# A change to a kernel

A Trainium2 kernel in raw Bass. Each change is traced through the code before it is run; then its result is given, and at the end why.

## The inputs

From the reference program:

~~~python
D_MODEL = 1024
BATCH = 1
SEQ = 512
DEPTH = 1
HEAD_DIM = 64
N_HEADS_A = 8
N_HEADS_B = 8
N_HEADS = N_HEADS_A + N_HEADS_B
D_A = N_HEADS_A * HEAD_DIM
D_B = N_HEADS_B * HEAD_DIM
D_MIX = D_A + D_B
N_IDX_HEADS = 4
IDX_DIM = 64
TOPK_MAX = 256
DIL_PATTERNS = ((128, 1), (512, 4), (2048, 16))
BLOCK = 128
N_BUCKETS = 32
MAX_DISTANCE = 128
EPS = 1e-6
SPLITS = (D_A, D_A, D_A, D_A, N_IDX_HEADS * IDX_DIM, IDX_DIM, N_IDX_HEADS, D_B, D_B, D_B, D_B)
D_IN = sum(SPLITS)
N_HEADS_2 = 8
N_KV = 2
GROUP = N_HEADS_2 // N_KV
ROT_DIM = HEAD_DIM // 4
ROPE_THETA = 500000.0
CMP_BLOCK = 32
CMP_STRIDE = 16
CMP_HIDDEN = 4 * HEAD_DIM
SEL_BLOCK = 64
SEL_TOPK = 16
WINDOW = 512
Q_BLOCK = 128
N_NSA_BRANCHES = 3
ATTN_WIDTH = N_HEADS_2 * HEAD_DIM
KV_WIDTH = N_KV * HEAD_DIM
POOL_WIDTH = 512
POOL_WINDOWS = (2, 4, 8, 16)
POOL_GROUP = POOL_WIDTH // len(POOL_WINDOWS)
D_FF = 4 * D_MODEL
IN_WIDTH = sum(IN_SIZES)
NEG_INF = -1e30
FORCE_SCORE = 1e4
_drawn_inputs = setup_inputs
def setup_inputs(seed=0):
    out = dict(first_inputs(seed))
    for name, value in second_inputs(seed + 1).items():
        if name != "x":
            out[name + "_2"] = value
    return out
def setup_inputs(seed=0):
    import zlib
    import numpy as np
    out = dict(_drawn_inputs(seed))
    spreads = {}
    factors = {'norm_gain': 5.57,
     'rel_bias': 6.114,
     'q_norm_a': 8.0,
     'k_norm_a': 8.0,
     'q_norm_b': 8.0,
     'k_norm_b': 8.0,
     'cmp_pe_k_2': 64.0,
     'cmp_pe_v_2': 64.0,
     'norm_mix_2': 8.0,
     'cmp_k_w1_2': 8.0,
     'cmp_k_w2_2': 8.0,
     'cmp_v_w1_2': 8.0,
     'cmp_v_w2_2': 8.0,
     'w_branch_attn_2': 8.0,
     'pool_scale_2': 25.301,
     'norm_mlp_2': 37.083}
    for name, (base, spread) in spreads.items():
        noise = np.random.default_rng([zlib.crc32(name.encode()), seed]).standard_normal(out[name].shape)
        drawn = base * np.exp(spread * noise) if base else spread * noise
        out[name] = __import__('jax').numpy.asarray(drawn.astype(out[name].dtype))
    for name, factor in factors.items():
        out[name] = (out[name] * factor).astype(out[name].dtype)
    return out
~~~

## The kernel

This version passes the check below. Parts that the changes do not touch are left out, as marked.

~~~python
from contextlib import ExitStack
import numpy as np
import concourse.bass as bass
from concourse import mybir
F32 = mybir.dt.float32
F32R = mybir.dt.float32r
ALU = mybir.AluOpType
ACT = mybir.ActivationFunctionType
AX = mybir.AxisListType
P = 128
S = 512
D = 1024
NT = S // P
KC = D // P
HD = 64
# ... lines 16 to 36 left out
NCP = NC + 1
# ... lines 38 to 43 left out
COPIES = 16
RING = 3
SLOT = 8 * 512
UNIT = 1024
FIRST = IDX_HEADS * HD + HD + IDX_HEADS
RAW_UNITS, HI_UNITS = 5, 4
PAIR = 2 * D
PAIR_PLACES = 6
NF = DFF // P
NP = NF // 2
# ... lines 54 to 78 left out
    half = N_BUCKETS // 2
# ... lines 80 to 83 left out
    add = np.zeros((2 * NH, VEC), np.float32)
# ... lines 85 to 96 left out
def weight_units(w):
    w1, w2 = w["w_in"], w["w_in_2"]
    def rows(a, c, n, u):
# ... lines 100 to 104 left out
    def nats(a, name, c, n=512):
        return [(name, u, *rows(a, c, n, u)) for u in range(4)]
# ... lines 107 to 116 left out
def build(nc, w, out):
# ... lines 118 to 122 left out
    sums_kept = nc.dram_tensor("sums_kept", (NP, P, PAIR), F32).ap()
    x_kept = nc.dram_tensor("x_kept", (NT, P, D), F32).ap()
    copies = nc.dram_tensor("bias_copies", (COPIES, 2 * NH, VEC), F32).ap()
# ... lines 126 to 178 left out
    with ExitStack() as ctx:
        def sb(name, shape):
            return ctx.enter_context(nc.sbuf_tensor(name, shape, F32))
        def sem(name):
            return ctx.enter_context(nc.semaphore(name))
# ... lines 184 to 189 left out
        wring = sb("wring", [P, (RAW_UNITS + HI_UNITS) * UNIT + KC * S])
# ... lines 191 to 197 left out
        arena = sb("arena", [P, ARENA])
# ... lines 199 to 261 left out
        vdiag = region(G2 * 4 * HD).rearrange("p (g n) -> p g n", g=G2)
# ... lines 263 to 279 left out
        places = {"x": x_at, "hT": hT_at, "wring": wring_at, "arena": arena_at, "junk": junk_at}
# ... lines 281 to 284 left out
        h_lo = half("h_lo", KC * S, ("wring", (RAW_UNITS + HI_UNITS) * UNIT))
# ... lines 286 to 320 left out
        u_lo = [half(f"u_lo{n}", UNIT, ("wring", UNIT * n)) for n in range(RAW_UNITS)]
        u_hi = [half(f"u_hi{n}", UNIT, ("wring", UNIT * (RAW_UNITS + n))) for n in range(HI_UNITS)]
        branch_at = [2 * SLOT + UNIT * n for n in range(5)]
        br_lo = [half(f"br_lo{n}", UNIT, ("wring", branch_at[n])) for n in range(3)]
        br_hi = [half(f"br_hi{n}", UNIT, ("wring", branch_at[3 + n])) for n in range(2)]
# ... lines 326 to 356 left out
        w2o_lo = [half(f"w2o_lo{n}", SLOT, ("wring", SLOT * n)) for n in range(2)]
        m_hi = [half(f"m_hi{k}", S, ("arena", 2 * SLOT + S * k if k < 6 else 26720 + S * (k - 6))) for k in range(KC)]
        m_lo = [half(f"m_lo{k}", S, ("arena", ga_at + S * k)) for k in range(KC)]
        unit_at = [16384, 18528, 18528 + 2 * D]
        unit_at.append(uT_at)
        w_hi = [half(f"w_hi{n}", D, ("arena", at)) for n, at in enumerate(unit_at)]
        w_lo = [half(f"w_lo{n}", D, ("arena", at + D)) for n, at in enumerate(unit_at)]
        ring3 = lambda m: m % 3 if m else 3
        s_hi = [half(f"s_hi{n}", PAIR, ("arena", at)) for n, at in enumerate((20576, 16384, 18528, 22624))]
        s_lo = [half(f"s_lo{n}", PAIR, ("wring", PAIR * n)) for n in range(PAIR_PLACES)]
        f_at = (("arena", 26720), ("hT", 0), ("hT", 2 * D), ("arena", 24672), ("arena", 27744))
        f_low_at = (("wring", 12288), ("hT", D), ("hT", 3 * D), ("arena", 24672 + D), ("junk", 0))
        f_hi = [half(f"f_hi{n}", D, at) for n, at in enumerate(f_at)]
        f_lo = [half(f"f_lo{n}", D, at) for n, at in enumerate(f_low_at)]
        f_sum = [wring[:, 12288:12288 + D], hT[:, D:2 * D], hT[:, 3 * D:4 * D], arena[:, 24672 + D:24672 + 2 * D], junk[:, 0:D]]
        f_place = lambda m: 4 if m == 1 else m % 4
        pair_place = lambda m: (m + 2) % PAIR_PLACES
        pair_raw = lambda m: wring[:, PAIR * pair_place(m):PAIR * (pair_place(m) + 1)]
        sum_raw = [(wring[:, SLOT + PAIR * n:SLOT + PAIR * n + D], wring[:, SLOT + PAIR * n + D:SLOT + PAIR * (n + 1)]) for n in range(2)]
        sum_raw += [(junk[:, 0:D], arena[:, 27744:27744 + D])]
        f1_at = (2 * SLOT, 2 * SLOT + PAIR, 0, PAIR)
        def f1_half(h):
# ... lines 379 to 385 stand in the diff
            at = 256 if i == 1 else 0
            return bank[2 + u % 2][:, at:at + (i + 1) * P]
        def score_of2(u):
            i = steps2[u][0]
            at = 256 if i <= 1 and u % 4 >= 2 else 0
            return bank[2 + u % 2][:, at:at + (i + 1) * P]
        ident = consts[:, C_ID:C_ID + P]
        strip0 = consts[:, C_STRIP:C_STRIP + S]
        ss = stats[:, 0:12]
        rs = stats[:, 12:24]
        wi = stats[:, 88:104].rearrange("p (i h) -> p i h", i=NT)
        wiT = region(S, zT_at + 4 * S)[HD:HD + IDX_HEADS, :]
        diag = [region(P, zT_at + P * i) for i in range(NT)]
        ones = region(P, zT_at + P * NT)
        rs_row = [xflat[:, at0 + 2560:at0 + 2944], stats[:, 284:412]]
        assert at0 + 2944 == NT * D
        top8 = stats[:, 104:112]
        squares_sum = stats[:, 24:56]
        head_norm = stats[:, 56:88]
        den = stats[:, 112:112 + NS]
        negm = stats[:, 176:176 + NS]
        gr = stats[:, 240:248]
        cm = stats[:, 248:280]
        cden = stats[:, 280:312]
        ssf = stats[:, 112:120]
        first_half = stats[:, 120:124]
        rsf = stats[:, 316:320]
        den2 = stats[:, 320:320 + NS]
        rope_tmp = [junk[:, 256 * n:256 * n + 256] for n in range(4)]
        x_tile_in = [sem(f"x_tile_in{i}") for i in range(NT)]
        x_in = sem("x_in")
        consts_in = sem("consts_in")
# ... lines 418 to 424 stand in the diff
        ki_scaled = sem("ki_scaled")
        ki_hi_done = sem("ki_hi_done")
        ki_lo_done = sem("ki_lo_done")
        z_done = sem("z_done")
        gb_done = sem("gb_done")
        small_in = sem("small_in")
        table_in = sem("table_in")
        small2_in = sem("small2_in")
        ckv_in = [sem(f"ckv_in{m}") for m in range(2)]
        gfin_in = sem("gfin_in")
        w_in = [sem(f"w_in{r}") for r in range(RING)]
        vec_full = sem("vec_full")
        vec_done = sem("vec_done")
        vec_out = sem("vec_out")
        strips_b_in = sem("strips_b_in")
        strips_a_in = [sem(f"strips_a_in{c}") for c in range(4)]
        strip0_in = sem("strip0_in")
        wo_in = [sem(f"wo_in{n}") for n in range(4)]
        ss_done = sem("ss_done")
        diag_done = sem("diag_done")
        sq_done = sem("sq_done")
# ... lines 446 to 450 left out
        r_full = sem("r_full")
        r_free = sem("r_free")
        rel_full = sem("rel_full")
        rel_taken = sem("rel_taken")
        rel_free = sem("rel_free")
        summed_done = sem("summed_done")
        head_root_done = sem("head_root_done")
        head_inv_done = sem("head_inv_done")
        headed_done = sem("headed_done")
        qk_hi_done = sem("qk_hi_done")
        mixed_hi_done = sem("mixed_hi_done")
        mixed_lo_done = sem("mixed_lo_done")
        masks_done = sem("masks_done")
        combo_done = sem("combo_done")
        s_full = sem("s_full")
        l_done = sem("l_done")
        e_done = sem("e_done")
        pv_done = sem("pv_done")
        o_free = sem("o_free")
        side_full = sem("side_full")
        side_free = sem("side_free")
# ... lines 472 to 478 stand in the diff
        pool_chain = sem("pool_chain")
        cs_full = sem("cs_full")
        cl_done = sem("cl_done")
        ce_done = sem("ce_done")
        cp_done = sem("cp_done")
        co_full = sem("co_full")
        co_free = sem("co_free")
        mix_done = sem("mix_done")
        unit_in = [sem(f"unit_in{n}") for n in range(RAW_UNITS)]
        branch_in = [sem(f"branch_in{n}") for n in range(3)]
        nat_used = sem("nat_used")
        u_hi_done = sem("u_hi_done")
        u_lo_done = sem("u_lo_done")
        br_hi_done = sem("br_hi_done")
        br_lo_done = sem("br_lo_done")
        wo_hi_done = sem("wo_hi_done")
        wo_lo_done = sem("wo_lo_done")
        w2o_hi_done = sem("w2o_hi_done")
        w2o_lo_done = sem("w2o_lo_done")
        m_hi_done = sem("m_hi_done")
        m_lo_done = sem("m_lo_done")
# ... lines 500 to 513 left out
        scaled = sem("scaled")
        pt_hi_done = sem("pt_hi_done")
        lo_rows_done = sem("lo_rows_done")
        turned_done = sem("turned_done")
        h_lo_done = sem("h_lo_done")
        h_hi_done = sem("h_hi_done")
        w_hi_done = sem("w_hi_done")
        w_lo_done = sem("w_lo_done")
        pair_used = sem("pair_used")
        w_summed = sem("w_summed")
        sums_out = [sem(f"sums_out{n}") for n in range(2)]
        side_sum_done = sem("side_sum_done")
        side_diff_done = sem("side_diff_done")
        s_hi_done = sem("s_hi_done")
        f_hi_done = sem("f_hi_done")
        f_lo_done = sem("f_lo_done")
        p_full = sem("p_full")
        added = sem("added")
        inverse_done = sem("inverse_done")
        relu_done = sem("relu_done")
        dve_step = sem("dve_step")
        y_done = sem("y_done")
# ... lines 536 to 541 stand in the diff
        def slot(name, width=512):
            s = number[name] % RING
            return wring[:, s * SLOT:(s + 1) * SLOT].rearrange("p (k n) -> p k n", n=width)
        R_BRANCH, R_OUT2, R_FF = 2 * NT, 2 * NT + 2 * KC, 4 * NT + 2 * KC
        def last_use(name):
            if name == "block2":
                return r_full, R_OUT2
            if name[:2] == "wo" or name[:3] == "w2o":
                return r_full, (R_BRANCH if name[:2] == "wo" else R_FF) - (1 if name[-1] == "0" else 0)
        def halves(name, i, c):
            return KC + 2 * NT * ("h2", "h3").index(name) + 2 * i + c
        def unit_free(u):
            name, k, _, _ = units[u]
            if name in NATS and k < 3:
                return nat_used, 3 * NATS.index(name) + k + 1
            return a_full, AT[(name, LAST_ORDER[name][3] if name in HEADED else k)] + 1
        def raw_unit(u):
            return wring[:, UNIT * (u % RAW_UNITS):UNIT * (u % RAW_UNITS) + unit_cols(u)]
        def unit_cols(u):
            width = units[u][2]
            return 2 * width if units[u][0] in NATS else KC * width
        block = ctx.enter_context(nc.Block())
        @block.sync
        def _(sp):
# ... lines 566 to 572 left out
            def load_branch(e):
# ... lines 574 to 576 left out
                for at, cols, width, view in branch[e]:
                    dst = wring[:, branch_at[e % 3] + at:branch_at[e % 3] + at + cols]
# ... lines 579 to 596 left out
            for u in range(RAW_UNITS, U2):
                load_unit(u)
                c = u - unit_of[("za", 0)]
                if c >= 0:
                    sp.wait_ge(l_done, NH * (c + 1))
                    for p in range(0, P, COPIES):
                        diagonal = bass.AP(copies.tensor, 2 * c * VEC + P - 1 - p, [[2 * NH * VEC - 1, COPIES], [VEC, 2], [1, S]])
                        sp.dma_start(strips[p:p + COPIES, 2 * c:2 * c + 2, :], diagonal).then_inc(strips_a_in[c], 16)
# ... lines 605 to 612 left out
            sp.dma_start(wo_raw(1, 0, 4), wo[:, 0:4, 512:D]).then_inc(wo_in[2], 16)
            for n, (name, parts) in enumerate(groups):
                if n >= RING:
                    done, value = last_use(groups[n - RING][0])
                    sp.wait_ge(done, value)
                if name in ("w2o0", "w2o1"):
                    sp.wait_ge(a_full, A2_END)
                for at, cols, width, view in parts:
                    sp.dma_start(slot(name, width)[:, :, at:at + cols], view).then_inc(w_in[n % RING], 16)
                if name == "wo1":
                    for u in range(U2, U2 + RAW_UNITS):
                        load_unit(u)
                    sp.wait_ge(pv_done, NS)
                    for i in range(NT):
                        sp.dma_start(x[:, i, :], w["x"][0, i * P:(i + 1) * P, :]).then_inc(x_in, 16)
                    sp.dma_start(strip0, w["consts"][:, C_STRIP:C_STRIP + S]).then_inc(strip0_in, 16)
                if name == "block2":
                    for u in range(U2 + RAW_UNITS, len(units)):
                        load_unit(u)
                        if U2 + 5 <= u < U2 + 9:
                            i = u - U2 - 5
# ... lines 634 to 640 stand in the diff
                        if U2 + 9 <= u < U2 + 15:
                            for piece in range(*{9: (0, 2), 10: (2, 4), 11: (4, 6), 12: (6, 8), 13: (8, 12), 14: (12, 16)}[u - U2]):
                                m, at = piece // 8, 512 * (piece % 8)
                                src = w[("cmp_k_w1_2", "cmp_v_w1_2")[m]]
                                sp.dma_start(ckv_raw[m][:, at:at + 512], src[:, at:at + 512]).then_inc(ckv_in[m], 16)
                    for e in range(3):
                        load_branch(e)
                if name == "w2o1":
                    sp.wait_ge(pv_done, 2 * NS)
                    sp.wait_ge(x_out, 16 * NT)
                    for i in range(NT):
                        sp.dma_start(x[:, i, :], x_kept[i]).then_inc(x_back, 16)
                    for e in range(3, KC):
                        load_branch(e)
            for h in range(4):
                sp.wait_ge(*last_use("block2" if h < 2 else "w2o0"))
                sp.dma_start(f1_half(h), f1_cols(h)).then_inc(half_in[h], 16)
            def load_pair(j):
                if j < 2:
                    sp.wait_ge(*last_use("w2o1"))
# ... lines 661 to 673 stand in the diff
            load_pair(1)
            for j in range(NP):
                if j == 0:
                    load_pair(2)
                keep_sums(j)
# ... lines 679 to 685 stand in the diff
                if m >= PAIR_PLACES:
                    sp.wait_ge(pair_used, m - PAIR_PLACES + 1)
                raw, j, done = pair_raw(m), m % NP, piece_in[pair_place(m)]
                if m < NP:
                    row = 2 * P * j
                    sp.dma_start(raw[:, 0:S], w["w_ff2_2"][row:row + P, 0:S]).then_inc(done, 16)
                    sp.dma_start(raw[:, S:2 * S], w["w_ff2_2"][row + P:row + 2 * P, S:D]).then_inc(done, 16)
                    sp.dma_start(raw[:, 2 * S:3 * S], sums_kept[j][:, 0:S]).then_inc(done, 16)
                else:
                    sp.dma_start(raw[:, S:PAIR], sums_kept[j][:, S:PAIR]).then_inc(done, 16)
                if m == NP + 4:
                    sp.dma_start(gfin, w["norm_final_2"].to_broadcast([P, D])).then_inc(gfin_in, 16)
            for order, i in enumerate((2, 3, 0, 1)):
                for n in range(2):
                    if (i, n) == (1, 1):
                        continue
                    sp.wait_ge((y_done, y_scaled)[n], order + 1)
                    sp.dma_start(out[0, i * P:(i + 1) * P, 512 * n:512 * (n + 1)], x[:, i, 512 * n:512 * (n + 1)]).then_inc(out_done, 16)
            sp.wait_ge(out_done, 32 * NT)
        def unit_arrived(eng, u):
            eng.wait_ge(unit_in[u % RAW_UNITS], 16 * sum(len(units[m][3]) for m in range(u % RAW_UNITS, u + 1, RAW_UNITS)))
# ... lines 707 to 713 left out
        def _(pe):
# ... lines 715 to 725 left out
            def three(b, weights, cols, act, rows, weights_first, start, stop):
                (w_high, w_low), (a_high, a_low) = weights, act
                for n, (wt, a) in enumerate(((w_high, a_high), (w_high, a_low), (w_low, a_high))):
                    lhs, rhs = wt[:, cols], a[:, rows]
# ... lines 730 to 761 left out
                    pe.wait_ge(u_lo_done, u + 1)
                    a_bank((name, e))
                for k in chunks:
                    last = three(bank[AT[(name, e)] % 2][0:width, :], unit(u), slice(k * width, (k + 1) * width), (h_hi, h_lo),
                                 slice(k * S, (k + 1) * S), True, k == 0, k == KC - 1)
                if chunks[-1] == KC - 1:
                    last.then_inc(a_full, 1)
            def h_transposes(name, xn, base, tiles=range(NT)):
                for i in tiles:
                    pe.wait_ge(xn_done, base - NT + i + 1)
                    for c in range(2):
                        b = t_bank((name, i, c))
                        for k in range(4):
                            last = nc.tensor.transpose(b[:, k * P:(k + 1) * P],
                                                       xn[:, i % 2, (4 * c + k) * P:(4 * c + k + 1) * P], ident)
                        last.then_inc(t_full, 1)
            def turn_heads(g, i):
                pe.wait_ge(headed_done, NT * ("kb", "qb", "ka", "qa").index(g) + i + 1)
                b = t_bank(("qk", g, i))
                for c in range(4):
                    last = nc.tensor.transpose(b[:, c * P:(c + 1) * P], raws[i][:, c * P:(c + 1) * P], ident)
                last.then_inc(t_full, 1)
# ... lines 784 to 790 stand in the diff
                if k == 0:
                    pe.wait_ge(first_hi_done, 1)
                    pe.wait_ge(h_hi_done, 1)
                    for m, width in enumerate((P, P, HD + IDX_HEADS)):
                        mm(bank[m][0:width, :], first_hi[:, 0, m * P:m * P + width], h_hi[:, 0:S], start=True, stop=False)
                    pe.wait_ge(first_lo_done, 1)
                    for m, width in enumerate((P, P, HD + IDX_HEADS)):
                        mm(bank[m][0:width, :], first_lo[:, 0, m * P:m * P + width], h_hi[:, 0:S], start=False, stop=False)
                    pe.wait_ge(h_lo_done, 1)
                    for m, width in enumerate((P, P, HD + IDX_HEADS)):
                        mm(bank[m][0:width, :], first_hi[:, 0, m * P:m * P + width], h_lo[:, 0:S], start=False, stop=False)
                    continue
                pe.wait_ge(first_lo_done, k + 1)
                pe.wait_ge(h_lo_done, k + 1)
                for m, width in enumerate((P, P, HD + IDX_HEADS)):
                    cols = slice(m * P, m * P + width)
                    last = three(bank[m][0:width, :], (first_hi[:, k, :], first_lo[:, k, :]), cols, (h_hi, h_lo),
                                 slice(k * S, (k + 1) * S), True, False, k == KC - 1)
                    if k == KC - 1:
                        last.then_inc(a_full, 1)
# ... lines 811 to 817 stand in the diff
                last = mm(b[:, i * P:(i + 1) * P], ones, diag[i], start=True, stop=True)
            last.then_inc(t_full, 1)
            rows = lambda h: slice((h % 2) * HD, (h % 2) * HD + HD)
            def index_products(i, c):
                r = 4 * (i - 1) + 2 * c
                if r == 0:
                    pe.wait_ge(vec_done, 1)
                    pe.wait_ge(qi_lo_done, 2)
                    pe.wait_ge(ki_lo_done, 1)
                else:
                    pe.wait_ge(rel_taken, r)
                for n, (q, k) in enumerate(((qi_hi, ki_hi), (qi_hi, ki_lo), (qi_lo, ki_hi))):
                    for h in range(2):
                        last = mm(bank[6 + h][:, 0:(i + 1) * P], q[rows(h), c, i * P:(i + 1) * P],
                                  k[rows(h), 0:(i + 1) * P], start=(n == 0), stop=(n == 2))
                        if n == 2:
                            last.then_inc(rel_full, 1)
            def index_weights():
                pe.wait_ge(a_free, AT[("ki", 0)] + 1)
                b = t_bank(("wi", 0))
                for i in range(NT):
# ... lines 839 to 856 left out
            def pair1(t, done):
                for n, (q, k) in enumerate(((Q_HI, K_HI), (Q_HI, K_LO), (Q_LO, K_HI))):
                    for u in (t, t + 1):
                        i, br, h = steps1[u]
                        m = "ba".index(br)
                        last = mm(score_of1(u), qk1_half[rows(h), m, h // 2, q, i * P:(i + 1) * P],
                                  qk1_half[rows(h), m, h // 2, k, 0:(i + 1) * P], start=(n == 0), stop=(n == 2))
# ... lines 864 to 1063 left out
            def pair2(t, done):
                for n, (q, k) in enumerate(((q2T_hi, kT2_hi), (q2T_hi, kT2_lo), (q2T_lo, kT2_hi))):
                    for u in (t, t + 1):
                        i, br, h = steps2[u]
                        m = G2 * "sw".index(br) + h // GROUP
                        last = mm(score_of2(u), q[rows(h), h // 2, i * P:(i + 1) * P],
                                  k[rows(h), m, 0:(i + 1) * P], start=(n == 0), stop=(n == 2))
# ... lines 1071 to 1225 left out
        def _(act):
# ... lines 1227 to 1231 left out
            def take(tile):
# ... lines 1233 to 1281 left out
                elif kind == "vcmp":
                    for r in range(4):
                        rows = slice(NCP * r, NCP * r + NCP)
                        last = run(vdiag[rows, :, r * HD:(r + 1) * HD], b[rows, 0:G2 * HD].rearrange("p (g d) -> p g d", g=G2), ACT.Copy)
# ... lines 1286 to 1312 left out
            def head_high(g, i):
                n = TT[("qk", g, i)]
                act.wait_ge(t_full, n + 1)
                if (g, i) == ("ka", 0):
                    act.wait_ge(rel_free, IDX_HEADS * (NT - 1))
                    act.wait_ge(vec_out, 16)
# ... lines 1319 to 1330 left out
            def branch_high(e):
# ... lines 1332 to 1336 left out
                run(br_hi[e % 3][:, :], wring[:, branch_at[e % 3]:branch_at[e % 3] + UNIT], ACT.Copy).then_inc(br_hi_done, 1)
# ... lines 1338 to 1488 left out
                    act.wait_ge(*((t_full, n + 1) if m < 2 else (side_full, m - 1)))
                    run(kT2_hi[:, m, :], bank[4 + n % 2 if m < 2 else 4 + m][:, :], ACT.Copy).then_inc(qk2_hi_done, 1)
                else:
                    c = m - 4
                    n = TT[("q2", c)] if c < 2 else 0
                    act.wait_ge(*((t_full, n + 1) if c < 2 else (side_full, c + 1)))
                    run(q2T_hi[:, c, :], bank[4 + n % 2 if c < 2 else 4 + c][:, :], ACT.Copy, scale=SCALE).then_inc(qk2_hi_done, 1)
            for tile in A2[:A2_DENSE]:
                kind, i = tile
                if tile in (("pool", 2), ("pool", 3)):
                    for m in range(2):
                        split_high(2 * (i - 2) + m)
                if tile == ("pool", 0):
                    hidden_high(1)
                if tile in (("pool", 1), ("pool", 2)):
                    block_high(i - 1)
                if tile == ("ga", 0):
                    for m in range(4, 8):
                        split_high(m)
                    act.wait_ge(x_out, 16 * NT)
                    for n, br in enumerate("sw"):
# ... lines 1510 to 1516 stand in the diff
                    act.wait_ge(a_free, AT[("vcmp", 0)] + 1)
                    run(vdiag_hi[:, :], vdiag.rearrange("p g n -> p (g n)"), ACT.Copy).then_inc(kc_hi_done, 1)
                if tile == ("ga", 4):
                    act.wait_ge(small2_in, 48)
                    run(poolw_hi[:, :], poolw.rearrange("p g d -> p (g d)"), ACT.Copy).then_inc(pool_hi_done, 1)
                    for g in range(4):
                        act.wait_ge(pooled, g + 1)
                        run(uT_hi[:, g * S:(g + 1) * S], uT[:, g, :], ACT.Copy).then_inc(pool_hi_done, 1)
                if tile == ("gb", 0):
                    for n in range(2):
                        act.wait_ge(cl_done, n + 1)
                        run(ec_of[n], ec_of[n], ACT.Exp).then_inc(ce_done, 1)
                dense(tile)
                if kind == "rawk":
                    nc.scalar.preload_act_table(ACT.Gelu_apprx_tanh)
            def attn_high(i):
                act.wait_ge(attn_done, 2 * i + 2)
                act.wait_ge(a_full, A2_END)
                run(a_hi[:, :].rearrange("p (k s) -> p k s", k=4)[:, :, i * P:(i + 1) * P],
                    attnT[:, :, i * P:(i + 1) * P], ACT.Copy).then_inc(at_hi_done, 1)
            def late_gates(n):
# ... lines 1538 to 1589 left out
            for e in range(KC):
# ... lines 1591 to 1593 left out
                run(w2o_hi[n][:, c], wring[:, SLOT * n:SLOT * (n + 1)][:, c], ACT.Copy).then_inc(w2o_hi_done, 1)
# ... lines 1595 to 1606 left out
                    act.wait_ge(a_full, AT[("ff", m - 3)] + 1)
                src, dst = unit_raw(m)
                run(dst, src, ACT.Copy).then_inc(w_hi_done, 1)
            def load_half(h):
                act.wait_ge(w_lo_done, 2 * (h - 4) + 2)
                act.dma_start(f1_half(h), f1_cols(h)).then_inc(half_in[h % 4], 16)
            for i in range(NT):
                if i >= 1:
                    input_high("h3", i - 1)
                squares(2 * NT, R_OUT2, i)
                if i in (1, 2):
                    unit_hi(i - 1)
            input_high("h3", NT - 1)
            unit_hi(2)
            def place_free(m, side):
                if m >= 4:
                    act.wait_ge(pair_used, m - 3)
                elif side == "w":
                    act.wait_ge(a_full, AT[("ff", min(NF - 3 + m, NF - 1))] + 1)
                elif m > 0:
                    act.wait_ge(a_full, A2_END + NF)
# ... lines 1628 to 1634 stand in the diff
                run(s_hi[m % 4][:, 0:PAIR - at], pair_raw(m)[:, at:PAIR], ACT.Copy).then_inc(s_hi_done, 1)
            def side_high(m):
                if m != 1:
                    place_free(m, "f")
                f, hi, total = ff_pair(m % NP), f_hi[f_place(m)], f_sum[f_place(m)]
                if m < NP:
                    act.wait_ge(side_diff_done, m + 1)
                    run(hi[:, 0:512], f[:, 256:768], ACT.Copy)
                    run(hi[:, 512:D], total[:, 512:D], ACT.Copy).then_inc(f_hi_done, 1)
                else:
                    act.wait_ge(side_sum_done, NP + 2 * (m - NP) + 2)
                    run(hi[:, 0:512].rearrange("p (q s) -> p q s", q=2), f.rearrange("p (q s) -> p q s", q=4)[:, 0:4:3, :], ACT.Copy)
                    run(hi[:, 512:768], total[:, 512:768], ACT.Copy).then_inc(f_hi_done, 1)
            load_half(4)
            for c in range(NF):
                if c + 3 < NF:
                    unit_hi(c + 3)
                take(("ff", c))
                if c % 2 == 1 and c // 2 + 5 < NF // 2:
                    load_half(c // 2 + 5)
                if c == NF - 3:
# ... lines 1656 to 1696 left out
        def _(dve):
# ... lines 1698 to 1733 left out
            def branch_low(e):
                dve.wait_ge(br_hi_done, e + 1)
                v.tensor_tensor(br_lo[e % 3][:, :], wring[:, branch_at[e % 3]:branch_at[e % 3] + UNIT],
# ... lines 1737 to 1836 left out
            def bias1(t):
                i, br, h = steps1[t]
                if br == "a":
                    if i == 0 and h % 2 == 0:
                        dve.wait_ge(strips_a_in[h // 2], 16 * P // COPIES)
# ... lines 1842 to 1877 left out
            dve.wait_ge(strips_b_in, 16 * P // COPIES)
# ... lines 1879 to 1968 left out
            for m in range(2):
                pe_at = (V_PEK, V_PEV)[m]
                for g in range(G2):
                    n = TT[("kv", m, g)]
                    dve.wait_ge(t_full, n + 1)
                    for half in range(2):
                        rows = slice(half * HD, (half + 1) * HD)
                        src = bank[4 + n % 2][rows, 16 * half:16 * half + NC * 16].rearrange("p (c j) -> p c j", j=16)
                        pos = small[rows, pe_at:pe_at + 16].unsqueeze(1).to_broadcast([HD, NC, 16])
                        last = v.tensor_tensor(blk[m][rows, g, :, :], src, pos, ALU.add)
# ... lines 1979 to 2031 left out
            for r in range(2):
                rows = slice(r * HD, (r + 1) * HD)
                last = v.tensor_copy(kcT[rows, :, r, 0:NC], bank[4 + n % 2][rows, 0:G2 * NCP].rearrange("p (g c) -> p g c", g=G2)[:, :, 0:NC])
# ... lines 2035 to 2038 left out
            v.tensor_tensor(vdiag_lo[:, :], vdiag.rearrange("p g n -> p (g n)"), vdiag_hi[:, :].bitcast(F32), ALU.subtract).then_inc(kc_lo_done, 1)
            low(U2 + 27)
            by_head = lambda a: a.rearrange("p (i h c) -> p i h c", i=2, h=NH)
            for n in range(2):
                e = ec_of[n]
                m = cm[:, 16 * n:16 * n + 16]
                rows = lambda a: a.rearrange("p (h c) -> p h c", c=NCP)
# ... lines 2046 to 2048 left out
                step(v.tensor_reduce(m, rows(e), AX.X, ALU.max))
                v.tensor_tensor(rows(e), rows(e), m.unsqueeze(2).to_broadcast([P, 16, NCP]), ALU.subtract).then_inc(cl_done, 1)
# ... lines 2051 to 2147 left out
            for e in range(KC):
# ... lines 2149 to 2157 left out
                v.tensor_tensor(w2o_lo[n][:, c], wring[:, SLOT * n:SLOT * (n + 1)][:, c], w2o_hi[n][:, c].bitcast(F32), ALU.subtract)\
# ... lines 2159 to 2240 left out
                add(2 + t, t, 1, ALU.add, 10 + 2 * t)
            for n, i in enumerate((2, 0, 3, 1)):
                half_of(i, 1, n + 1)
            dve.wait_ge(p_full, 11)
            add(4, 2, 0, ALU.add, 6)
            add(4, 0, 0, ALU.add, 9)
            invert(0, 2)
            finish(0, 2)
            dve.wait_ge(p_full, 12)
            add(5, 3, 0, ALU.add, 8)
            add(5, 1, 0, ALU.add, 11)
            invert(1, 3)
            finish(1, 3)
            dve.wait_ge(p_full, 13)
            add(6, 0, 0, ALU.add, 20)
            invert(2, 0)
            dve.wait_ge(p_full, 14)
            add(7, 1, 0, ALU.add, 22)
            finish(2, 0)
            invert(3, 1)
            finish(3, 1)
# ... lines 2262 to 2268 stand in the diff
            pool.wait_ge(vec_out, 16)
            pitch = 2 * NH * VEC
            def send_strip(n):
                pool.wait_ge(nat_used, n + 1)
                p = n * COPIES
                diagonal = bass.AP(copies.tensor, NH * VEC + P - 1 - p, [[pitch - 1, COPIES], [VEC, NH], [1, S]])
                pool.dma_start(strips[p:p + COPIES, :, :], diagonal).then_inc(strips_b_in, 16)
            def scale_heads(g):
                by_head = lambda a: a.rearrange("p (h d) -> p h d", h=NH)
                pool.wait_ge(head_inv_done, ("kb", "qb", "ka", "qa").index(g) + 1)
                for i in range(NT):
                    by = head_norm[:, NH * i:NH * i + NH].unsqueeze(2).to_broadcast([P, NH, HD])
                    nc.gpsimd.tensor_tensor(by_head(raws[i]), by_head(raws[i]), by, ALU.mult).then_inc(headed_done, 1)
            pool.wait_ge(ss_done, NT)
            for n in range(3):
                send_strip(n)
            scale_heads("kb")
            for n in range(3, 6):
                send_strip(n)
            scale_heads("qb")
            for n in range(6, 8):
# ... lines 2290 to 2296 stand in the diff
                    pool.wait_ge(strips_a_in[h // 2], 16 * P // COPIES)
                if c >= 2:
                    pool.wait_ge(l_done, combos[c - 2] + 1)
                g.tensor_tensor(combo[c % 2][:, 0:(i + 1) * P], strips[:, h, (NT - 1 - i) * P:S], mask_of[i], ALU.add)\
                    .then_inc(combo_done, 1)
            for m in range(5, 9):
                n, k, count = WO[m]
                pool.wait_ge(wo_lo_done, m)
                pool.wait_ge(wo_hi_done, m + 1)
                g.tensor_tensor(wo_low_of(n, k, count), wo_raw(n, k, count), wo_high_of(n, k, count).bitcast(F32), ALU.subtract)\
                    .then_inc(wo_lo_done, 1)
            pool.wait_ge(xn_done, NT)
            pool.wait_ge(r_full, R_BRANCH)
# ... lines 2310 to 2316 stand in the diff
                ins.then_inc(pool_chain, 1)
                pool.wait_ge(pool_chain, chain[0])
            for n, width in enumerate(POOL_WINDOWS):
                pool.wait_ge(a_free, AT[("pool", n)] + 1)
                src, shift, k = uT[:, n, :], 1, 0
                while shift < width:
                    dst = ptmp[k % 2]
                    g.tensor_copy(dst[:, 0:shift], src[:, 0:shift])
                    link(g.tensor_tensor(dst[:, shift:S], src[:, shift:S], src[:, 0:S - shift], ALU.add))
                    src, shift, k = dst, 2 * shift, k + 1
                if n == 0:
                    pool.wait_ge(consts_in, 32)
                g.tensor_tensor(src[:, 0:16], src[:, 0:16], consts[:, C_INV + 16 * n:C_INV + 16 * n + 16], ALU.mult)
                link(g.tensor_scalar(src[:, 16:S], src[:, 16:S], 1.0 / width, None, ALU.mult))
                g.tensor_tensor(uT[:, n, :], src, uT[:, n, :], ALU.subtract).then_inc(pooled, 1)
                pool.wait_ge(pooled, n + 1)
            def add_turned(o):
                pool.wait_ge(turned_done, o + 1)
                pool.wait_ge(o_free, NS // NH + o + 1)
                if o >= 1:
                    pool.wait_ge(attn_done, o)
                place = attnT[:, o % G2 * 2:o % G2 * 2 + 2, o // G2 * P:(o // G2 + 1) * P]
                g.tensor_tensor(place, place, turned.rearrange("p (m s) -> p m s", m=2), ALU.add).then_inc(attn_done, 1)
            for u, (i, br, h) in enumerate(steps2):
                if u % 2 == 0:
                    pool.wait_ge(rden_done, u // 2 + 1)
                place = logits2[u % 6][:, 0:(i + 1) * P]
                at = (NH if br == "s" else 2 * NH) + h
                g.tensor_scalar(place, place, den2[:, u:u + 1], gates[:, i, at:at + 1], ALU.mult, ALU.mult).then_inc(scaled, 1)
                if u in (3, 5, 7, 9):
                    n = (u - 3) // 2
                    pool.wait_ge(a_free, AT[("pm", n)] + 1)
                    g.tensor_tensor(pm_lo[:, n * S:(n + 1) * S], pmT[:, n, :], pm_hi[:, n * S:(n + 1) * S].bitcast(F32), ALU.subtract)\
                        .then_inc(pm_lo_done, 1)
                if u >= 15 and u % NH == NH - 1:
                    add_turned((u - 15) // NH)
                if u in (59, 61):
                    pool.wait_ge(br_hi_done, 1)
                    part = slice((u - 59) * 256, (u - 59) * 256 + 512)
                    g.tensor_tensor(br_lo[0][:, part], wring[:, branch_at[0]:branch_at[0] + UNIT][:, part], br_hi[0][:, part].bitcast(F32),
                                    ALU.subtract).then_inc(br_lo_done, 1)
            def side_totals(j):
                pool.wait_ge(a_free, AT[("ff", 2 * j + 1)] + 1)
                f = ff_pair(j)
                g.tensor_tensor(f[:, 256:512], f[:, 256:512], f[:, 768:D], ALU.add)
# ... lines 2362 to 2375 stand in the diff
                raw = pair_raw(m)
                g.tensor_tensor(raw[:, 3 * S:PAIR], raw[:, 0:S], raw[:, S:2 * S], ALU.add).then_inc(w_summed, 1)
            def side_sum(m):
                if m >= 4:
                    pool.wait_ge(pair_used, m - 3)
                elif m > 1:
                    pool.wait_ge(a_full, A2_END + NF)
                f, total = ff_pair(m % NP), f_sum[f_place(m)]
                at = 512 if m < NP else 768
                g.tensor_tensor(total[:, at:at + 256], f[:, 0:256], f[:, 768:D], ALU.add).then_inc(side_sum_done, 1)
                if m >= NP:
                    pool.wait_ge(side_sum_done, NP + 2 * (m - NP) + 1)
                    g.tensor_tensor(total[:, 512:768], f[:, 512:768], total[:, 768:D], ALU.subtract).then_inc(side_sum_done, 1)
            pool.wait_ge(h_lo_done, halves("h3", NT - 1, 1) + 1)
            for j in range(NP):
                pair_sums(j)
                if j >= 8:
                    side_totals(j - 8)
            for j in range(8, 13):
                side_totals(j)
            weight_sum(0)
# ... lines 2397 to 2416 left out
_DIRECT = ("x", "rel_bias", "w_in", "w_out", "w_in_2", "cmp_k_w1_2", "cmp_k_w2_2", "cmp_v_w1_2", "cmp_v_w2_2",
           "w_branch_attn_2", "pool_w_2", "w_branch_pool_2", "w_out_2", "w_ff1_2", "w_ff2_2")
# ... lines 2419 to 2445 left out
~~~

## The check

Each version is built for the chip and then run in the instruction-level simulator with its race detector on. The run must end, and the outputs must be finite and agree with the reference within bounds. A version can fail by a data race, a semaphore race, a deadlock, NaN or inf, wrong values, a read of memory that it has not written, or a refusal by the build. The simulator fills memory that was never written with NaN and refuses most reads of bytes that still belong to an earlier tile.

## Change 1, to the kernel above

~~~diff
--- before.py
+++ after.py
@@ -379,7 +379,11 @@
             return wring[:, f1_at[h % 4]:f1_at[h % 4] + PAIR].rearrange("p (k n) -> p k n", k=KC)
         def f1_cols(h):
             return w["w_ff1_2"][:, 2 * P * h:2 * P * (h + 1)].rearrange("(k p) n -> p k n", p=P)
-        sum_out = [wring[:, 12288:12288 + D], arena[:, 26720:26720 + D]]
+        def w2_rows(half, q, side):
+            rows = w["w_ff2_2"].rearrange("(j n p) d -> n j p d", n=2, p=P)[half]
+            return rows[4 * q:4 * q + 4, :, S * side:S * (side + 1)]
+        def kept_rows(half, q):
+            return sums_kept[4 * q:4 * q + 4, :, S * half:S * (half + 1)]
         ff_pair = lambda j: ffT[:, 2 * j:2 * j + 2, :].rearrange("p c s -> p (c s)")
         def score_of1(u):
             i = steps1[u][0]
@@ -418,7 +422,7 @@
         piece_in = [sem(f"piece_in{k}") for k in range(KC)]
         first_hi_done = sem("first_hi_done")
         first_lo_done = sem("first_lo_done")
-        ones_done = sem("ones_done")
+        filled_done = sem("filled_done")
         rs_done = sem("rs_done")
         qi_hi_done = sem("qi_hi_done")
         qi_lo_done = sem("qi_lo_done")
@@ -472,7 +476,6 @@
         qk2_hi_done = sem("qk2_hi_done")
         kc_hi_done = sem("kc_hi_done")
         kc_lo_done = sem("kc_lo_done")
-        zeroed = sem("zeroed")
         rope_done = sem("rope_done")
         kcn_done = sem("kcn_done")
         pooled = sem("pooled")
@@ -536,6 +539,8 @@
         y_gained = sem("y_gained")
         half_in = [sem(f"half_in{n}") for n in range(4)]
         sum_in = [piece_in[6], piece_in[7], sem("sum_in")]
+        copied, copied_from = [vec_out, strips_b_in], (16, 16 * P // COPIES)
+        rows_added = sem("rows_added")
         y_scaled = sem("y_scaled")
         half_done = sem("half_done")
         out_done = sem("out_done")
@@ -634,7 +639,7 @@
                             sp.wait_ge(xn_done, i + 1)
                             sp.dma_start(x_kept[i], x[:, i, :]).then_inc(x_out, 16)
                         if u == U2 + 5:
-                            sp.wait_ge(zeroed, 1)
+                            sp.wait_ge(filled_done, 2)
                             for m, a in enumerate(("cmp_k_w2_2", "cmp_v_w2_2")):
                                 sp.dma_start(ccw[:, m, :, :], w[a].rearrange("(k p) d -> p k d", p=P)).then_inc(small2_in, 16)
                             sp.dma_start(poolw, w["pool_w_2"].rearrange("g c d -> c g d")).then_inc(small2_in, 16)
@@ -661,13 +666,12 @@
                 elif j == 2:
                     sp.wait_ge(xn_done, 2 * NT)
                 else:
-                    sp.wait_ge(sums_out[(j - 3) % 2], 48 * ((j - 3) // 2 + 1))
+                    sp.wait_ge(sums_out[(j - 3) % 2], 32 * ((j - 3) // 2 + 1))
                 for n in range(2):
                     sp.dma_start(sum_raw[j % 3][n], w["w_ff2_2"][P * (2 * j + n):P * (2 * j + n + 1), :]).then_inc(sum_in[j % 3], 16)
             def keep_sums(j):
-                sp.wait_ge(w_summed, 4 * j + 4)
+                sp.wait_ge(w_summed, 2 * j + 2)
                 lower, upper = sum_raw[j % 3]
-                sp.dma_start(sums_kept[j][:, 0:D], sum_out[j % 2]).then_inc(sums_out[j % 2], 16)
                 sp.dma_start(sums_kept[j][:, D:D + S], lower[:, S:D]).then_inc(sums_out[j % 2], 16)
                 sp.dma_start(sums_kept[j][:, D + S:PAIR], upper[:, 0:S]).then_inc(sums_out[j % 2], 16)
             load_pair(0)
@@ -679,7 +683,8 @@
                 if 0 < j and j + 2 < NP:
                     load_pair(j + 2)
             for n in range(2):
-                sp.wait_ge(sums_out[n], 48 * NP // 2)
+                sp.wait_ge(sums_out[n], 32 * NP // 2)
+            sp.wait_ge(rows_added, 128)
             for m in range(2 * NP):
                 if 2 <= m < PAIR_PLACES:
                     sp.wait_ge(w_lo_done, 4 * (6 + m // 2))
@@ -784,7 +789,7 @@
             def fill(work, t):
                 for _, (name, e), k in [f for f in work if f[0] == t]:
                     t_unit(name, e, [k])
-            pe.wait_ge(ones_done, 1)
+            pe.wait_ge(filled_done, 1)
             for _ in range(12):
                 mm(bank[3][:, 0:P], ones, ones, start=True, stop=True)
             for k in range(KC):
@@ -811,7 +816,7 @@
             pe.wait_ge(table_in, 48)
             mm(bank[6][0:2 * NH, 0:512], table_sb, bucket_sb[:, 0:512], start=True, stop=True)
             mm(bank[7][0:2 * NH, 0:P], table_sb, bucket_sb[:, 512:VEC], start=True, stop=True).then_inc(vec_full, 1)
-            pe.wait_ge(ones_done, 1)
+            pe.wait_ge(filled_done, 1)
             pe.wait_ge(diag_done, NT)
             b = t_bank(("rsb", 0))
             for i in range(NT):
@@ -1510,7 +1515,7 @@
                         act.wait_ge(a_free, AT[("kv2" if br == "s" else "kwvg", NT - 1)] + 1)
                         run(v2_both[:, n, :, :, 0, :], v2[br].rearrange("p i (g d) -> p i g d", g=G2), ACT.Copy).then_inc(v2_hi_done, 1)
                 if kind == "hidk":
-                    act.wait_ge(zeroed, 1)
+                    act.wait_ge(filled_done, 2)
                 if tile == ("ga", 7):
                     act.wait_ge(t_free, TT[("kcT", 0)] + 1)
                     run(kcT_hi[:, :], kcT.rearrange("p g r c -> p (g r c)"), ACT.Copy).then_inc(kc_hi_done, 1)
@@ -1628,7 +1633,7 @@
             def pair_high(m):
                 place_free(m, "w")
                 if m < NP:
-                    act.wait_ge(w_summed, 4 * NP + m + 1)
+                    act.wait_ge(w_summed, 2 * NP + m + 1)
                 else:
                     pair_arrived(act, m)
                 at = 0 if m < NP else S
@@ -2262,7 +2267,7 @@
         @block.gpsimd
         def _(pool):
             g = nc.gpsimd
-            g.memset(ones, 1.0).then_inc(ones_done, 1)
+            g.memset(ones, 1.0).then_inc(filled_done, 1)
             pool.wait_ge(vec_done, 1)
             pool.dma_start(copies.rearrange("m h x -> h m x"), vec.unsqueeze(1).to_broadcast([2 * NH, COPIES, VEC]))\
                 .then_inc(vec_out, 16)
@@ -2290,7 +2295,14 @@
                 send_strip(n)
             scale_heads("ka")
             scale_heads("qa")
+            for half in range(2):
+                for q in range(4):
+                    pool.dma_start(kept_rows(half, q), w2_rows(half, q, half)).then_inc(copied[half], 16)
             pool.wait_ge(masks_done, NT - 1)
+            for half in range(2):
+                pool.wait_ge(copied[half], copied_from[half] + 64)
+                for q in range(4):
+                    pool.dma_start(kept_rows(half, q), w2_rows(half, q, 1 - half), accum_op=ALU.add).then_inc(rows_added, 16)
             for c, t in enumerate(combos):
                 i, _, h = steps1[t]
                 if i == 1 and h % 2 == 0:
@@ -2310,7 +2322,7 @@
             pool.wait_ge(t_free, TT[("mx", NS // NH - 1)] + 1)
             for z in (hidk, hidv):
                 g.memset(z, 0.0)
-            g.memset(vdiag, 0.0).then_inc(zeroed, 1)
+            g.memset(vdiag, 0.0).then_inc(filled_done, 1)
             chain = [0]
             def link(ins):
                 chain[0] += 1
@@ -2362,14 +2374,8 @@
                 g.tensor_tensor(f[:, 512:768], f[:, 512:768], f[:, 0:256], ALU.add)
             def pair_sums(j):
                 pool.wait_ge(sum_in[j % 3], (16, 16, 0)[j % 3] + 32 * (j // 3 + 1))
-                if j >= 2:
-                    pool.wait_ge(sums_out[j % 2], 48 * (j // 2))
                 (b11, b12), (b21, b22) = ((a[:, 0:S], a[:, S:D]) for a in sum_raw[j % 3])
-                g.tensor_tensor(sum_out[j % 2][:, 0:S], b11, b12, ALU.add).then_inc(w_summed, 1)
-                g.tensor_tensor(sum_out[j % 2][:, S:D], b21, b22, ALU.add).then_inc(w_summed, 1)
-                pool.wait_ge(w_summed, 4 * j + 1)
                 g.tensor_tensor(b12, b12, b22, ALU.subtract).then_inc(w_summed, 1)
-                pool.wait_ge(w_summed, 4 * j + 2)
                 g.tensor_tensor(b21, b21, b11, ALU.subtract).then_inc(w_summed, 1)
             def weight_sum(m):
                 pair_arrived(pool, m)
~~~

### Trace

1. The hunks in order.
   - `sum_out` goes; `w2_rows` and `kept_rows` view `w_ff2_2` and `sums_kept`.
   - `ones_done` and `zeroed` become `filled_done`; `copied` aliases `vec_out` and `strips_b_in`; `rows_added` is new.
   - SP's `ccw` load waits `filled_done` 2.
   - `load_pair` waits 32s instead of 48s; `keep_sums` waits `2*j+2` and drops one store.
   - SP's closing waits become `32*NP//2`, plus `rows_added` 128.
   - PE waits `filled_done` 1 twice; ACT waits 2; `pair_high` waits `2*NP+m+1`.
   - Pool increments `filled_done` at both fills.
   - Pool issues 8 DRAM copies after `scale_heads("qa")`, then 8 accumulating DMAs after the masks wait.
   - `pair_sums` loses two adds and three waits.

2. Views. D_FF is 4096, so NF = 32 and NP = 16. `rearrange("(j n p) d -> n j p d", n=2, p=P)[half]` gives [16, 128, 1024]; a slice with q gives [4, 128, 512]. `sums_kept[4*q:4*q+4, :, 512*half:...]` is also [4, 128, 512]. At q = 3 the j range is 12 to 15, inside 16.

3. Values. For half 0 the copy takes side 0, which is b11, and the addition takes side 1, b12. That is the old `b11 + b12` in columns 0:S. For half 1 the copy takes side 1, b22, and the addition side 0, b21: the old `b21 + b22` in S:D. Values agree apart from no rounding change, since a two-term add commutes.

4. Engine legality. Is an accumulating DMA legal from Pool? The Trainium skill's DMA page puts per-element accumulation on SWDGE only, which Pool is. Both sides are DRAM fp32, without a cast. Each DMA has 512 runs of 2 KiB, and destination elements are named once.

5. Copy before accumulate. The same page warns that an accumulate loses another write landing in between and asks for the earlier DMA's semaphore. Half 0: `vec_out` holds 16, four copies add 64, and the wait is 16+64 = 80, the full total. Half 1: eight strips give 8*16 = 128, plus 64 is 192, again the full total. No partial sum of in-flight DMAs reaches either total. Accumulates of different (half, q) touch disjoint elements.

6. Readers. The eight accumulates raise `rows_added` to 8*16 = 128; SP waits 128 before the loop over m that reads `sums_kept[j][:, 0:S]` and `[:, S:PAIR]`. `keep_sums` stores only D:PAIR, disjoint from 0:D. SP also waits 32*8 = 256 on each `sums_out`: eight pairs of two stores each. Closed.

7. Do the old waits on `vec_out` still mean what they did? Pool itself runs `pool.wait_ge(vec_out, 16)` before any strip or new copy is issued. The new increments therefore come after 16 is reached, and ACT's wait for 16 in `head_high` is satisfied only by the first DMA.

8. The same question for `strips_b_in`. DVE has `dve.wait_ge(strips_b_in, 16 * P // COPIES)`, value 128. Pool issues strips 6 and 7, then `scale_heads("ka")` and `("qa")`, then the copies of half 1 with no wait on `strips_b_in`. If a strip were still in flight, the copies' increments could help reach 128 early. Between them Pool waits `head_inv_done` 3 and 4. ACT's transposed "ka" work also waits `rel_free`. SP's loads of `strips` on `strips_a_in` wait for `l_done`, itself after DVE's bias work. Which DVE line raises `head_inv_done` relative to the strip wait is left out. The order is thus not disproved; it remains a possible semaphore race whose deciding lines are absent.

9. `filled_done`. Pool adds 1 after `ones`, and 1 more after `vdiag`, far later behind `t_free` and `r_full`. PE's first wait for 1 can be met only by the first memset, and the second follows it on the same engine. SP and ACT need 2, which only the last memset gives; `hidk` and `hidv` precede it as before. No other printed user of the old names remains.

10. `pair_sums`. The first subtraction writes b12 from b12 and b22; the second writes b21 from b21 and b11. They share no written bytes, so the dropped intermediate waits protect nothing. Previously the waits protected reads of b12 and b21 by the adds, which are gone. The sums are 2 per pair: j = 0 gives 2, j = 7 gives 16, j = 15 gives 32. `keep_sums(15)` waits 32. `weight_sum(0)` then gives 33, which is `2*NP + 0 + 1`.

11. Ring of raws. At loop j = 1, after `keep_sums(1)`, `load_pair(3)` waits `sums_out[0]` 32, all of pair 0. Pair 2's stores are issued later, so they cannot meet it. At j = 2, `load_pair(4)` waits `sums_out[1]` 32, pair 1. At j = 13, `load_pair(15)` waits `sums_out[0]` 32*7 = 224: pairs 0, 2, ..., 12. Pair 14 is not yet issued. Does the lost Pool wait on `sums_out[j % 2]` matter? It guarded only `sum_out`; a raw's reuse is guarded by `load_pair` and then `sum_in`.

12. Removed buffers. `wring[:, 12288:...]` and `arena[:, 26720:...]` simply lose their earlier writes. Later users such as `side_sum(0)` come after Pool's wait on `h_lo_done`, which already admitted writes to the first. ACT's `pair_high` still waits for counts beyond all pair sums.

13. Deadlock. The new copies need no other engine, and their waits precede only combos. SP's `rows_added` wait comes long after Pool passed that point; no cycle appears. Semaphore count is unchanged: two names out, two in.

14. Weighing. Arithmetic, counts, views and DRAM ordering all close. The riskiest access is the accumulate into `sums_kept`, closed by `pool.wait_ge(copied[half], copied_from[half] + 64)`. The residual danger is DVE's wait for 128 on the shared `strips_b_in`, not shown to be unordered by the printed lines. The forecast is a pass, with a semaphore race as the main alternative.

Verdict before the run: it passes the check (chance of passing: 66 in 100).

### Result

The version failed with a semaphore race.

~~~text
SemaphoreRace: DVE (I-8954) waits for semaphore $137 strips_b_in >= 128, which can be met by Pool (I-10688) (incremented it to 16), Pool (I-10690) (incremented it to 32), Pool (I-10692) (incremented it to 48), Pool (I-10699) (incremented it to 64), Pool (I-10701) (incremented it to 80), Pool (I-10703) (incremented it to 96), Pool (I-10710) (incremented it to 112), Pool (I-10712) (incremented it to 128) and also by Pool (I-10701) (incremented it to 80), Pool (I-10703) (incremented it to 96), Pool (I-10710) (incremented it to 112), Pool (I-10712) (incremented it to 128), Pool (I-10727) (incremented it to 144), Pool (I-10728) (incremented it to 160), Pool (I-10729) (incremented it to 176), Pool (I-10730) (incremented it to 192): on hardware the wait may pass after either.
~~~

## Trying a fix

Step 8's possible race is the fault: I-10727 to I-10730, half 1's copies, add 64 on `strips_b_in` and, with the last four of eight strips, also make DVE's 128. Pool must see 128 first; `copied_from` already holds that value, and no semaphore is added.

~~~diff
--- before.py
+++ after.py
@@ -2297,4 +2297,5 @@
             scale_heads("qa")
             for half in range(2):
+                pool.wait_ge(copied[half], copied_from[half])
                 for q in range(4):
                     pool.dma_start(kept_rows(half, q), w2_rows(half, q, half)).then_inc(copied[half], 16)
~~~

Half 1's copies are issued only after all eight strips have raised `strips_b_in` to 128, so their increments are ordered after those that DVE counts. For half 0 the wait repeats Pool's earlier wait for 16. The strips are already issued and need nothing later, so no deadlock should follow. The totals 80 and 192 stay. What remains is a second fault that the race hid, in the accumulating DMAs or the thinned `pair_sums` waits. Chance of passing: 85 in 100.

The patched version passed the check.

The run confirms that the added wait removes the reported race and that no second fault shows in the check; the patched version was not run on a chip. The patch cures the fault. It gives up the overlap of half 1's copies with strips still in flight. "Pool must see 128 first" is too narrow: an order after DVE's wait would also do.

## Why change 1 failed

An increment that a wait does not count is safe when it is ordered after that wait or after the increments that the wait counts. Half 1's copies were ordered after neither. Before the change, the printed lines raised `strips_b_in` only in `send_strip`, so DVE's threshold was also the full total.

A chip is exposed too. The Trainium skill's page "DMA: Bandwidth & Descriptors" states that a DMA's engines finish independently and that DMAs in flight on one semaphore can fill each other's count. DVE could then start on `strips` with rows missing. The lines of that read are left out, and harm on a chip is not run.

The trace in hindsight. Step 8 found the right place, with the right count and the missing wait, and then dropped it: "The order is thus not disproved; it remains a possible semaphore race". Step 14 ranked it below a pass. The assumption was that waits on `head_inv_done`, and ACT's wait on `rel_free`, might make the strips land first. None of the printed waits between the last strip and the copies names `strips_b_in`. The producer of `head_inv_done` is not printed, so that link could not be claimed as protection.

Step 7 held the contrast. For `vec_out`, Pool's own `pool.wait_ge(vec_out, 16)` closes the earlier use before new increments; for `strips_b_in` no such line stood before the copies, and the patched version supplies it. Step 5 was right that 192 is a full total, but that protects the accumulates, not DVE's earlier threshold of 128. Step 13's "their waits precede only combos" is too narrow: in Pool's program the waits hold back everything after them, the later memsets and `pair_sums` included. No deadlock came of it in the patched run.

To carry over. When new DMAs reuse a semaphore on which another engine waits for an earlier, lower total, look for an order that holds back their increments until that total has been reached or until the other engine's wait has passed; either is enough. A final wait for the full sum does not protect the earlier threshold.
